# Forming the transposed rows of the first two expert tiles directly with selection matmuls, without the copy to xg and the PE transposes

A Trainium2 kernel in raw Bass, reviewed for correctness before it was run.

## The reference

~~~python
import jax, jax.numpy as jnp
from jax import lax
import numpy as np
D_MODEL = 1024
BATCH = 1
SEQ = 128
DEPTH = 2
DEC_BATCH = 1
DEC_SEQ = 256
PAST_LEN = 128
GRID_W = 64
N_MIXERS = 2
N_HEADS = 16
N_KV_HEADS = 4
HEAD_DIM = D_MODEL // N_HEADS
Q_PER_KV = N_HEADS // N_KV_HEADS
ROPE_THETA = 10000.0
Q_BLOCK = 128
POOL_WINDOWS = (2, 4, 8, 16)
N_POOL_GROUPS = len(POOL_WINDOWS)
POOL_GROUP_DIM = D_MODEL // N_POOL_GROUPS
N_EXPERT_GROUPS = 4
EXPERTS_PER_GROUP = 8
N_EXPERTS = N_EXPERT_GROUPS * EXPERTS_PER_GROUP
TOP_K_IN_GROUP = 2
D_EXPERT = D_MODEL // 4
N_ATTN_LAYERS = (DEPTH + N_MIXERS - 1) // N_MIXERS
N_POOL_LAYERS = DEPTH // N_MIXERS
N_MOD = 6
EPS = 1e-6
kernel_name = "hybrid_diffusion_gqa_pool_hmoe_step"
F32 = jnp.float32
def rms_norm(x, g):
    xf = x.astype(F32)
    y = xf * lax.rsqrt(jnp.mean(xf * xf, axis=-1, keepdims=True) + EPS)
    return (y * g.astype(F32)).astype(x.dtype)
def ada_modulation(cond, w, b):
    m = jax.nn.silu(cond) @ w + b
    m = m.reshape(cond.shape[0], 1, N_MOD, D_MODEL)
    return tuple(m[:, :, i] for i in range(N_MOD))
def modulate(x, g, shift, scale):
    return rms_norm(x, g) * (1.0 + scale) + shift
def grid_rope_tables(length):
    rows = length // GRID_W
    row = jnp.broadcast_to(jnp.arange(rows, dtype=F32)[:, None], (rows, GRID_W)).reshape(-1)
    col = jnp.broadcast_to(jnp.arange(GRID_W, dtype=F32)[None, :], (rows, GRID_W)).reshape(-1)
    axis_dim = HEAD_DIM // 2
    inv_freq = jnp.power(ROPE_THETA, -jnp.arange(0, axis_dim, 2, dtype=F32) / axis_dim)
    ang = jnp.concatenate([row[:, None] * inv_freq, col[:, None] * inv_freq], axis=-1)
    return jnp.cos(ang), jnp.sin(ang)
def apply_grid_rope(x, cos, sin):
    B, L, n, _ = x.shape
    quarter = HEAD_DIM // 4
    xs = x.astype(F32).reshape(B, L, n, 2, 2, quarter)
    x1 = xs[..., 0, :]
    x2 = xs[..., 1, :]
    c = cos.reshape(1, L, 1, 2, quarter)
    s = sin.reshape(1, L, 1, 2, quarter)
    out = jnp.stack([x1 * c - x2 * s, x2 * c + x1 * s], axis=-2)
    return out.reshape(x.shape).astype(x.dtype)
def qkv_projection(h, w_qkv, q_g, k_g):
    B, L, _ = h.shape
    qkv = h @ w_qkv
    nq = N_HEADS * HEAD_DIM
    nk = N_KV_HEADS * HEAD_DIM
    q = qkv[..., :nq].reshape(B, L, N_HEADS, HEAD_DIM)
    k = qkv[..., nq:nq + nk].reshape(B, L, N_KV_HEADS, HEAD_DIM)
    v = qkv[..., nq + nk:].reshape(B, L, N_KV_HEADS, HEAD_DIM)
    return rms_norm(q, q_g), rms_norm(k, k_g), v
def block_attention(q, k, v):
    B, L, _, _ = q.shape
    nb = L // Q_BLOCK
    qb = q.reshape(B, nb, Q_BLOCK, N_KV_HEADS, Q_PER_KV, HEAD_DIM).transpose(1, 0, 2, 3, 4, 5)
    kf = k.astype(F32)
    vf = v.astype(F32)
    scale = HEAD_DIM ** -0.5
    def one_block(qblk):
        s = jnp.einsum('bqkgd,bskd->bkgqs', qblk.astype(F32), kf) * scale
        p = jax.nn.softmax(s, axis=-1)
        return jnp.einsum('bkgqs,bskd->bqkgd', p, vf).astype(v.dtype)
    o = lax.map(one_block, qb)
    return o.transpose(1, 0, 2, 3, 4, 5).reshape(B, L, N_HEADS * HEAD_DIM)
def attn_mixer_context(h, w_qkv, q_g, k_g, w_o):
    q, k, v = qkv_projection(h, w_qkv, q_g, k_g)
    o = block_attention(q, k, v)
    return o @ w_o, k, v
def attn_mixer_latent(h, k_ctx, v_ctx, w_qkv, q_g, k_g, w_o):
    q, k, v = qkv_projection(h, w_qkv, q_g, k_g)
    cos, sin = grid_rope_tables(h.shape[1])
    q = apply_grid_rope(q, cos, sin)
    k = apply_grid_rope(k, cos, sin)
    k_all = jnp.concatenate([k_ctx.astype(k.dtype), k], axis=1)
    v_all = jnp.concatenate([v_ctx.astype(v.dtype), v], axis=1)
    o = block_attention(q, k_all, v_all)
    return o @ w_o
def multi_scale_pool(h, w_pool, scale):
    B, L, D = h.shape
    hf = h.astype(F32)
    csum = jnp.concatenate([jnp.zeros((B, 1, D), F32), jnp.cumsum(hf, axis=1)], axis=1)
    csum = csum.reshape(B, L + 1, N_POOL_GROUPS, POOL_GROUP_DIM)
    win = jnp.array(POOL_WINDOWS, dtype=jnp.int32)
    left = win // 2
    right = win - left - 1
    t = jnp.arange(L, dtype=jnp.int32)[:, None]
    lo = jnp.maximum(t - left, 0)
    hi = jnp.minimum(t + right + 1, L)
    gi = jnp.arange(N_POOL_GROUPS)[None, :]
    window_sum = csum[:, hi, gi] - csum[:, lo, gi]
    mean = window_sum / (hi - lo).astype(F32)[None, :, :, None]
    diff = mean - hf.reshape(B, L, N_POOL_GROUPS, POOL_GROUP_DIM)
    out = jnp.einsum('blgc,gcd->blgd', diff, w_pool.astype(F32)).reshape(B, L, D)
    return (out * scale.astype(F32)).astype(h.dtype)
def hierarchical_moe(h, w_group, w_expert, w_gate, w_up, w_down):
    B, L, D = h.shape
    x = h.reshape(B * L, D)
    xf = x.astype(F32)
    group_logits = xf @ w_group.astype(F32)
    group_prob = jax.nn.softmax(group_logits, axis=-1)
    g_idx = jnp.argmax(group_logits, axis=-1)
    g_w = jnp.take_along_axis(group_prob, g_idx[:, None], axis=1)[:, 0]
    exp_logits = jnp.einsum('td,gde->tge', xf, w_expert.astype(F32))
    sel = jnp.take_along_axis(exp_logits, g_idx[:, None, None], axis=1)[:, 0]
    top_logit, top_j = lax.top_k(sel, TOP_K_IN_GROUP)
    weights = g_w[:, None] * jax.nn.softmax(top_logit, axis=-1)
    e_idx = g_idx[:, None] * EXPERTS_PER_GROUP + top_j
    combine = jnp.sum(jax.nn.one_hot(e_idx, N_EXPERTS, dtype=F32) * weights[..., None], axis=1)
    a = jnp.einsum('td,edf->tef', x, w_gate)
    b = jnp.einsum('td,edf->tef', x, w_up)
    hid = jax.nn.silu(a) * b * combine[:, :, None].astype(x.dtype)
    y = jnp.einsum('tef,efd->td', hid, w_down)
    return y.reshape(B, L, D)
def setup_inputs(seed: int = 0) -> dict:
    key = jax.random.key(seed)
    ks = jax.random.split(key, 24)
    def nrm(k, shape, s):
        return jax.random.normal(k, shape, F32) * s
    dq = (N_HEADS + 2 * N_KV_HEADS) * HEAD_DIM
    return {
        "x_prompt": nrm(ks[0], (BATCH, SEQ, D_MODEL), 1.0),
        "x_sample": nrm(ks[1], (DEC_BATCH, DEC_SEQ, D_MODEL), 1.0),
        "c": nrm(ks[2], (DEC_BATCH, D_MODEL), 1.0),
        "cache_k": nrm(ks[3], (DEC_BATCH, N_ATTN_LAYERS, PAST_LEN, N_KV_HEADS, HEAD_DIM), 1.0),
        "cache_v": nrm(ks[4], (DEC_BATCH, N_ATTN_LAYERS, PAST_LEN, N_KV_HEADS, HEAD_DIM), 1.0),
        "c_ctx": nrm(ks[5], (D_MODEL,), 1.0),
        "norm_mix_g": 1.0 + nrm(ks[6], (DEPTH, D_MODEL), 0.02),
        "norm_ffn_g": 1.0 + nrm(ks[7], (DEPTH, D_MODEL), 0.02),
        "ada_w": nrm(ks[8], (DEPTH, D_MODEL, N_MOD * D_MODEL), D_MODEL ** -0.5),
        "ada_b": nrm(ks[9], (DEPTH, N_MOD * D_MODEL), 0.02),
        "attn_w_qkv": nrm(ks[10], (N_ATTN_LAYERS, D_MODEL, dq), D_MODEL ** -0.5),
        "attn_q_norm": 1.0 + nrm(ks[11], (N_ATTN_LAYERS, HEAD_DIM), 0.02),
        "attn_k_norm": 1.0 + nrm(ks[12], (N_ATTN_LAYERS, HEAD_DIM), 0.02),
        "attn_w_o": nrm(ks[13], (N_ATTN_LAYERS, N_HEADS * HEAD_DIM, D_MODEL), (N_HEADS * HEAD_DIM) ** -0.5),
        "pool_w": nrm(ks[14], (N_POOL_LAYERS, N_POOL_GROUPS, POOL_GROUP_DIM, POOL_GROUP_DIM), POOL_GROUP_DIM ** -0.5),
        "pool_scale": 1.0 + nrm(ks[15], (N_POOL_LAYERS, D_MODEL), 0.1),
        "moe_w_group": nrm(ks[16], (DEPTH, D_MODEL, N_EXPERT_GROUPS), D_MODEL ** -0.5),
        "moe_w_expert": nrm(ks[17], (DEPTH, N_EXPERT_GROUPS, D_MODEL, EXPERTS_PER_GROUP), D_MODEL ** -0.5),
        "moe_w_gate": nrm(ks[18], (DEPTH, N_EXPERTS, D_MODEL, D_EXPERT), D_MODEL ** -0.5),
        "moe_w_up": nrm(ks[19], (DEPTH, N_EXPERTS, D_MODEL, D_EXPERT), D_MODEL ** -0.5),
        "moe_w_down": nrm(ks[20], (DEPTH, N_EXPERTS, D_EXPERT, D_MODEL), D_EXPERT ** -0.5),
    }
def reference(x_prompt, x_sample, c, cache_k, cache_v, c_ctx, norm_mix_g, norm_ffn_g, ada_w, ada_b,
              attn_w_qkv, attn_q_norm, attn_k_norm, attn_w_o, pool_w, pool_scale,
              moe_w_group, moe_w_expert, moe_w_gate, moe_w_up, moe_w_down):
    x = x_prompt
    cond_ctx = c_ctx[None, :]
    new_k_list = []
    new_v_list = []
    for l in range(DEPTH):
        sh1, sc1, g1, sh2, sc2, g2 = ada_modulation(cond_ctx, ada_w[l], ada_b[l])
        h = modulate(x, norm_mix_g[l], sh1, sc1)
        if l % N_MIXERS == 0:
            a = l // N_MIXERS
            m, k, v = attn_mixer_context(h, attn_w_qkv[a], attn_q_norm[a], attn_k_norm[a], attn_w_o[a])
            new_k_list.append(k)
            new_v_list.append(v)
        else:
            p = l // N_MIXERS
            m = multi_scale_pool(h, pool_w[p], pool_scale[p])
        x = x + g1 * m
        h = modulate(x, norm_ffn_g[l], sh2, sc2)
        x = x + g2 * hierarchical_moe(h, moe_w_group[l], moe_w_expert[l], moe_w_gate[l],
                                      moe_w_up[l], moe_w_down[l])
    y_prompt = x
    new_k = jnp.stack(new_k_list, axis=1)
    new_v = jnp.stack(new_v_list, axis=1)
    x = x_sample
    for l in range(DEPTH):
        sh1, sc1, g1, sh2, sc2, g2 = ada_modulation(c, ada_w[l], ada_b[l])
        h = modulate(x, norm_mix_g[l], sh1, sc1)
        if l % N_MIXERS == 0:
            a = l // N_MIXERS
            m = attn_mixer_latent(h, cache_k[:, a], cache_v[:, a], attn_w_qkv[a], attn_q_norm[a],
                                  attn_k_norm[a], attn_w_o[a])
        else:
            p = l // N_MIXERS
            m = multi_scale_pool(h, pool_w[p], pool_scale[p])
        x = x + g1 * m
        h = modulate(x, norm_ffn_g[l], sh2, sc2)
        x = x + g2 * hierarchical_moe(h, moe_w_group[l], moe_w_expert[l], moe_w_gate[l],
                                      moe_w_up[l], moe_w_down[l])
    y_sample = x
    return (y_prompt, y_sample, new_k, new_v)
_drawn_inputs = setup_inputs
def setup_inputs(seed=0):
    import zlib
    import numpy as np
    out = dict(_drawn_inputs(seed))
    spreads = {}
    factors = {'attn_q_norm': 3.36}
    for name, (base, spread) in spreads.items():
        noise = np.random.default_rng([zlib.crc32(name.encode()), seed]).standard_normal(out[name].shape)
        drawn = base * np.exp(spread * noise) if base else spread * noise
        out[name] = __import__('jax').numpy.asarray(drawn.astype(out[name].dtype))
    for name, factor in factors.items():
        out[name] = (out[name] * factor).astype(out[name].dtype)
    return out
~~~

## The kernel before

This version passed the check below.

Parts that the change does not touch are left out, as marked.

~~~python
from contextlib import ExitStack
import numpy as np
import concourse.bass as bass
from concourse import mybir
F32 = mybir.dt.float32
U32 = mybir.dt.uint32
ALU = mybir.AluOpType
ACT = mybir.ActivationFunctionType
AX = mybir.AxisListType
P = 128
D = 1024
KD = D // P
NTOK = 384
TT = NTOK // P
CTX = 128
HEADS, KVH, HD = 16, 4, 64
QKV = (HEADS + 2 * KVH) * HD
NORMED = (HEADS + KVH) * HD
KEYS = 512
NE, NG, EPG = 32, 4, 8
FE = 256
EPS = 1e-6
SCALE = HD ** -0.5
TC = 64
RING = 4
SLOTS = RING + 2
GATES = SLOTS + 1
LARGE = 7
EXTRA = 16
TILES = [(q,) for q in range(GATES)] + [(GATES,)] + [(q,) for q in range(GATES, GATES + LARGE)]
TILES += [(q, q + 1) for q in range(GATES + LARGE, NE, 2)]
NS = len(TILES)
NT = NS + EXTRA
LAST_TILE = [max(s for s in range(NS) if q in TILES[s]) for q in range(NE)]
FIRST_TILE = [min(s for s in range(NS) if q in TILES[s]) for q in range(NE)]
START = [TC * FIRST_TILE[q] + TC // 2 * TILES[FIRST_TILE[q]].index(q) for q in range(NE)]
CAP = [sum(TC // len(tile) for tile in TILES if q in tile) for q in range(NE)]
NBUF = 4
ACH = 512
NCH = 6 * D // ACH
NONE = 4096.0
NMOD = 6 * KD
CONDS = ((0, 0, CTX), (1, CTX, NTOK))
_COLS = {}
# ... lines 45 to 51 left out
NCONST = _n
WINDOWS = (2, 4, 8, 16)
SPAN = P + 8
NBAND = 2 * len(WINDOWS) * SPAN + len(WINDOWS) * CTX
# ... lines 56 to 113 left out
def build(nc, x_prompt, x_sample, c, cache_k, cache_v, c_ctx, norm_mix_g, norm_ffn_g, ada_w, ada_b,
# ... lines 115 to 117 left out
    with ExitStack() as ctx:
        def sb(name, shape, dt=F32):
            return ctx.enter_context(nc.sbuf_tensor(name, shape, dt))
        def sem(name):
            return ctx.enter_context(nc.semaphore(name))
# ... lines 123 to 173 left out
        ADA_AT = [i % 5 for i in range(2 * NCH - 1)] + [TAIL]
        ADA_USE = [ADA_AT[:i + 1].count(ADA_AT[i]) for i in range(2 * NCH)]
        ADA_PRIOR = [max([j for j in range(i) if ADA_AT[j] == ADA_AT[i]], default=-1) for i in range(2 * NCH)]
# ... lines 177 to 188 left out
        BAND_AT = {1: (0, SPAN), 2: (4 * SPAN, SPAN), 0: (8 * SPAN, CTX)}
# ... lines 190 to 200 left out
        SETS = (0, 4, 10, 2 * NCH)
        SET_BANK, VECTOR_BANK = (0, 1, 2), (2, 0, 2)
# ... lines 203 to 206 left out
        IN_X = KD * NTOK // (2 * FE)
        sixth_gu = [xT[:, :, :].rearrange("p k t -> p (k t)"), adas[:, 2:4, :].rearrange("p a n -> p (a n)")]
        sixth_down = flat_h[:, 0:2 * D]
        ROUND = 1.5 * 2 ** 29
# ... lines 211 to 214 left out
        bank = [ctx.enter_context(nc.psum_tensor(f"bank{i}", [P, 512], F32)) for i in range(3)]
        pairs = [ctx.enter_context(nc.psum_tensor(f"bank{i}", [P, 2, 512], F32)) for i in (3, 5)]
        bank += [pair[:, i, :] for pair in pairs for i in range(2)]
        bank.append(ctx.enter_context(nc.psum_tensor("bank7", [P, 512], F32)))
# ... lines 219 to 249 left out
        WIN_DMAS = [16] * RING + [16, 32, 32]
        WOUT_DMAS = [16] * RING + [32, 16]
        EXTRA_SLOT = SLOTS - 1
        LAST_OF_EXTRA_SLOT = NE - 3
# ... lines 254 to 267 left out
        def scattered_all(l, p):
            return 16 * users(l + 1, p, NBUF)
        def users(l, b, n):
            return l * ((NS - b + n - 1) // n)
        xg_mm, xgT_ready, gu_mm, silu_ready, hid_ready, hid_mm, hidT_ready, down_mm, y_ready = map(sem, (
# ... lines 273 to 277 left out
        AFTER_QKV = {g: 3 + g for g in range(1, 9)}
        ADA_STEPS = {1: 12, 2: 13, 3: 14, 4: 15, 5: 16, 7: 17, 9: 18, 11: 19, 13: 20, 15: 21, 16: 22, 17: 23}
        UNITS = [(t, kv, i) for t in (1, 2, 0) for kv in range(KVH) for i in range(2)]
        NU = len(UNITS)
        STEPS = NU + 4
        SIDE = {7: ("q", 0), 8: ("q", 1), 11: ("k", 0)}
        SIDE.update({4 * n + 6: ("o", n) for n in range(NU // 4)})
        SIDE_STEPS = sorted(SIDE)
        QK_NORM_STEP = 3
        MODS_STEP = 4
        WO_STEPS = {19 + d: d for d in range(KD)}
        WO_BANKS = (7, 2)
        QTILES = (1, 2, 0)
        TURNED = (("q", 1, 0), ("q", 1, 1), ("k", 1, 0), ("k", 0, 0), ("k", 2, 0), ("q", 2, 0), ("q", 2, 1))
        TURNED_BANKS = (3, 4, 5, 1, 0, 3, 4)
        PT_BANK, PT3_BANK = 1, 7
        POOL_ORDER = tuple(range(KD))
        POOL_BANKS = (6, 7, 0, 2, 3, 6, 7, 0)
        DIFF_BANKS = (3, 4, 6, 7, 0, 2, 3, 4)
        TILES_BACK = (1, 2, 0)
        RAW_BANKS = (1, 5)
        SUM_BANKS = {1: (6, 7), 2: (3, 4), 0: (0, 2)}
        STAT_BANKS = (6, 4)
        KEEP_BANKS = (1, 5, 3, 0, 1, 3)
        ROW_BANKS = (4, 5, 0, 6, 4, 5)
        FIRST = 2
        FIRST_BANKS = (1, 4)
# ... lines 305 to 310 left out
        def _(sp):
# ... lines 312 to 355 left out
            for l in range(2):
# ... lines 357 to 384 left out
                if l == 0:
                    sp.wait_ge(s_xg[FIRST], 16)
                    sp.dma_start(bands, bands_in).then_inc(s_bands, 16)
                def expert_at(s):
# ... lines 389 to 445 left out
        def _(pool):
            G = nc.gpsimd
# ... lines 448 to 456 left out
            for l in range(2):
# ... lines 458 to 460 left out
                else:
                    pool.wait_ge(mix_mm[2], KD)
                G.memset(xg, 0.0).then_inc(xg_clear, 1)
                G.memset(yout[:, NBUF - 1], 0.0).then_inc(xg_clear, 1)
                pool.wait_ge(idx_ready, l * 2 + 1)
                pool.wait_ge(xg_clear, l * 2 + 2)
                pool.wait_ge(s_rowsout, l * 48 + 48)
                rows = rows_dram[l].rearrange("t (a n) -> (t a) n", a=2)
                res = res_dram[l].rearrange("t (a n) -> (t a) n", a=2)
                def gather(s, b, copied, n, arrived):
# ... lines 471 to 473 left out
                    pool.indirect_dma_start(
                        xg[:, b], None, rows, bass.IndirectOffsetOnAxis(ap=gcur[:, b:b + 1], axis=0),
                        bounds_check=row_limit, oob_is_err=False).then_inc(arrived, 16)
                def scatter(s, p, copied, n, result, m, arrived):
                    G.tensor_copy(scur[:, p, :], sidx[:, bass.ds(s, 1)]).then_inc(copied, 1)
# ... lines 479 to 481 left out
                    pool.indirect_dma_start(
                        res, bass.IndirectOffsetOnAxis(ap=scur[:, p, :], axis=0),
                        yout[:, p], None, bounds_check=res_limit, oob_is_err=False).then_inc(arrived, 16)
                def step(s, b, n, more=True, old=True):
                    if more:
                        pool.wait_ge(xg_mm, l * NS + s + 1)
                        gather(s + NBUF, b, pool_order, n, s_xg[b])
                        n = n + 1
# ... lines 490 to 492 left out
                for b in range(FIRST, NBUF):
                    pool.reg_alu(row_limit, row_limit, 0, ALU.max)
                    pool.indirect_dma_start(
                        xg[:, b], None, rows, bass.IndirectOffsetOnAxis(ap=gidx[:, b:b + 1], axis=0),
                        bounds_check=row_limit, oob_is_err=False).then_inc(s_xg[b], 16)
                pool.wait_ge(idx_ready, l * 2 + 2)
                pool.reg_alu(res_limit, res_limit, 0, ALU.max)
                pool.indirect_dma_start(
                    res, bass.IndirectOffsetOnAxis(ap=sidx[:, NS - 1:NS], axis=0),
                    yout[:, NBUF - 1], None, bounds_check=res_limit, oob_is_err=False).then_inc(s_y[NBUF - 1], 16)
                pool.wait_ge(x_down[l], 1)
                n_extra = pool.value_load(extra_e[0:1, EXTRA:EXTRA + 1], min_val=0, max_val=EXTRA)
# ... lines 505 to 512 left out
                for s in range(NBUF * (loops + 1), NS - 1):
# ... lines 514 to 516 left out
                    if s == (NS - 1) // NBUF * NBUF:
                        with pool.If(n_extra > 0):
                            pool.wait_ge(xg_mm, l * NS + s + 1)
                            gather(NS, 0, x_idx[l], 0, xs_g[l])
                pool.wait_ge(s_y[0], scattered_all(l, 0))
# ... lines 522 to 532 left out
        def _(act):
            A = nc.scalar
# ... lines 535 to 554 left out
            def set_copy(n):
                act.wait_ge(ada_mm, SETS[n + 1])
                A.activation(adas[:, n, :], bank[SET_BANK[n]][:, :], ACT.Copy).then_inc(ada_copied, 1)
            for n in range(6):
                act.wait_ge(xt_mm, n + 1)
                t, q = n // 2, n % 2
                A.activation(xT[:, 4 * q:4 * q + 4, t * P:(t + 1) * P],
                             bank[4 + n % 2][:, :].rearrange("p (k t) -> p k t", k=4), ACT.Copy).then_inc(xt_copied, 1)
            set_copy(0)
            for g in range(9):
                t, n = QTILES[g // 3], g % 3
                act.wait_ge(qkv_mm, g + 1)
                b = bank[5 + g % 3]
                A.activation(qkv[:, t, n * 512:(n + 1) * 512], b[:, :], ACT.Copy).then_inc(qkv_copied, 1)
                w = min(512, NORMED - n * 512)
                if g >= 3:
# ... lines 571 to 591 left out
            for u in range(STEPS):
# ... lines 593 to 619 left out
                if u in SIDE:
                    job = SIDE[u]
                    four = bank[0][:, :].rearrange("p (k t) -> p k t", k=4)
                    if job[0] == "o":
                        t, c2 = UNITS[4 * job[1]][0], job[1] % 2
                        act.wait_ge(pv_mm, job[1] + 1)
                        A.activation(hT[:, 4 * c2:4 * c2 + 4, t * P:(t + 1) * P], four, ACT.Copy).then_inc(o_copied, 1)
                    else:
                        sides += 1
                        act.wait_ge(side_mm, sides)
                        if job[0] == "q":
                            A.activation(qT[:, 4 * job[1]:4 * job[1] + 4, 0:P], four, ACT.Copy).then_inc(side_copied, 1)
                        else:
                            for (parity, kv) in ((0, 0), (1, 0), (0, 1), (1, 1)):
# ... lines 634 to 636 left out
            def norm_act(n):
# ... lines 638 to 644 left out
                act.wait_ge(st_mm, m * 3 + 1)
                A.activation(sums, bank[STAT_BANKS[m]][:, 0:NTOK], ACT.Copy).then_inc(std_ready, 1)
                act.wait_ge(st_mm, m * 3 + 2)
                A.activation(ss[:, 8:11], bank[STAT_BANKS[m]][:, NTOK:NTOK + TT], ACT.Sqrt, scale=1.0 / (32 * D), bias=C("eps"))\
# ... lines 649 to 654 left out
            for l in range(2):
                if l:
# ... lines 657 to 664 left out
                    def raw(n):
                        t, q = TILES_BACK[n // 2], n % 2
                        act.wait_ge(xt_mm, 6 + n + 1)
                        A.activation(xT[:, 4 * q:4 * q + 4, t * P:(t + 1) * P],
                                     bank[RAW_BANKS[n % 2]][:, :].rearrange("p (k t) -> p k t", k=4), ACT.Copy)\
                            .then_inc(xt_copied, 1)
                    square(0)
# ... lines 672 to 685 left out
                def keep(n):
                    t, q = n // 2, n % 2
                    act.wait_ge(x1_mm, l * 6 + n + 1)
                    A.activation(xtok[:, t, q * 512:(q + 1) * 512], bank[KEEP_BANKS[n]][:, :], ACT.Copy).then_inc(x1_copied, 1)
                norm_act(2 * l)
                for n in range(4):
                    keep(n)
                modulate_act(2 * l, l, 4, 3, lambda k: hT[:, k, CTX:NTOK])
                act.wait_ge(lgT_mm, l + 1)
                A.activation(rt[0:NG + NE, 160:160 + NTOK], bank[7][0:NG + NE, 0:NTOK], ACT.Copy).then_inc(lgT_copied, 1)
                keep(4)
                keep(5)
                if l == 0:
                    act.wait_ge(s_out, 32)
                for n in range(6):
                    t, q = n // 2, n % 2
                    act.wait_ge(hb_mm, l * 6 + n + 1)
                    A.activation(rows_out[:, t, 512 * q:512 * q + 512], bank[ROW_BANKS[n]][:, :], ACT.Copy)\
                        .then_inc(hb_copied, 1)
                    if q:
                        act.wait_ge(hb_copied, l * 6 + n + 1)
                        act.dma_start(rows_dram[l][t * P:(t + 1) * P, :], rows_out[:, t, :]).then_inc(s_rowsout, 16)
                act.wait_ge(lg_read, l + 1)
                A.activation(rt[:, 112:124], rt[:, 112:124], ACT.Exp).then_inc(gexp, 1)
                act.wait_ge(apart, l + 1)
                A.activation(rt[:, 136:139], rt[:, 136:139], ACT.Exp).then_inc(texp, 1)
                for n in range(FIRST):
                    act.wait_ge(tab_mm, l * 4 + n + 1)
                    act.wait_ge(xg_clear, l * 2 + 2)
                    A.activation(xg[:, n], bank[FIRST_BANKS[n]][:, :], ACT.Copy).then_inc(texp, 1)
                for n in range(FIRST):
                    act.wait_ge(xg_mm, l * NS + n + 1)
                    act.wait_ge(s_rowsout, l * 48 + 48)
                    A.activation(xgT[:, n], bank[2][:, :], ACT.Copy).then_inc(xgT_ready, 1)
                def silu(s, p, old=True):
                    act.wait_ge(gu_mm, l * NS + s + 1)
                    if old:
                        act.wait_ge(hid_ready, l * NS + s - 1)
                    A.activation(gated[:, p], bank[p][:, 0:P], ACT.Silu).then_inc(silu_ready, 1)
                silu(0, 0, old=False)
                for s in range(1, RING + 2):
                    silu(s, s % 2, old=s > 1)
                loops = (NS - RING - 2) // 2
                with act.Fori(0, loops) as r:
                    for b in range(2):
                        silu(r * 2 + (RING + 2 + b), b)
                for s in range(RING + 2 + 2 * loops, NS):
                    silu(s, s % 2)
                act.wait_ge(x_down[l], 1)
                n_extra = act.value_load(extra_e[0:1, EXTRA:EXTRA + 1], min_val=0, max_val=EXTRA)
                def extra(j):
                    act.wait_ge(x_products[l], j * 3 + 2)
# ... lines 738 to 744 left out
        def _(dve):
            V = nc.vector
# ... lines 747 to 749 left out
            def scale_x(n):
                t = QTILES[n]
                dve.wait_ge(std_x, n + 1)
                order(V.reciprocal(ss[:, 12 + t:13 + t], ss[:, 4 + t:5 + t]))
                V.tensor_scalar(dg[:, t], ident, ss[:, 12 + t:13 + t], None, ALU.mult).then_inc(dgx_ready, 1)
            def turned(n):
                dve.wait_ge(hn_mm, n + 1)
# ... lines 757 to 908 left out
            def router(l):
# ... lines 910 to 927 left out
                dve.wait_ge(cnt_mm, l * 2 + 1)
                over, full = rt[0:NE, 152:153], rt[0:NE, 48:48 + NTOK // TC]
                own, excess, rank = (rt[0:NE, c:c + 1] for c in (153, 154, 155))
                key, above, at_rank, of_place = rt[0:NE, 0:NE], rt[0:NE, 160:192], rt[0:NE, 192:224], rt[0:NE, 156:159]
# ... lines 932 to 941 left out
                order(V.tensor_tensor(excess, bank[3][0:NE, 0:1], rt[0:NE, 157:158], ALU.subtract))
                order(V.tensor_tensor(full, excess.to_broadcast([NE, NTOK // TC]), C("full")[0:NE], ALU.is_gt))
                V.tensor_reduce(over, full, AX.X, ALU.add).then_inc(over_ready, 1)
                dve.wait_ge(cnt_mm, l * 2 + 2)
# ... lines 946 to 959 left out
                order(V.tensor_reduce(slot, rt[:, 256:448].rearrange("p (i e) -> p i e", e=NE), AX.X, ALU.add))
                order(V.tensor_scalar(rounded, slot, 0.5 - TC / 2, ROUND, ALU.add, ALU.add))
                order(V.tensor_scalar(tile_at, rounded, ROUND, None, ALU.subtract))
                order(V.tensor_tensor(place_at, slot, tile_at, ALU.subtract))
                first = rt[:, 12:24].rearrange("p (n i) -> p n i", n=FIRST)
                first_place = rt[:, 24:30].rearrange("p (t n) -> p t n", t=TT)
                of_first = [P, FIRST, 6]
                order(V.tensor_tensor(first, tile_at.unsqueeze(1).to_broadcast(of_first),
                                      C("tiles")[:, 0:FIRST].unsqueeze(2).to_broadcast(of_first), ALU.is_equal))
                order(V.scalar_tensor_tensor(first, place_at.unsqueeze(1).to_broadcast(of_first), 1.0, first, ALU.add, ALU.mult))
                order(V.scalar_tensor_tensor(first_place, first[:, :, 0:3].rearrange("p n t -> p t n"), -1.0,
                                             first[:, :, 3:6].rearrange("p n t -> p t n"), ALU.add, ALU.add))
                to_place = [P, TT, FIRST, TC]
                V.tensor_tensor(dg[:, :, :].rearrange("p t (n c) -> p t n c", n=FIRST),
                                C("place")[:, 0:TC].unsqueeze(1).unsqueeze(1).to_broadcast(to_place),
                                first_place.unsqueeze(3).to_broadcast(to_place), ALU.is_equal).then_inc(slots_ready, 1)
                by_tile, by_place = [P, 6, NT], [P, 6, P]
                dve.wait_ge(hb_mm, l * 6 + 6)
                order(V.tensor_tensor(in_tile, C("tiles").unsqueeze(1).to_broadcast(by_tile),
                                      tile_at.unsqueeze(2).to_broadcast(by_tile), ALU.is_equal))
                V.tensor_tensor(token_at, in_tile, C("token").unsqueeze(2).to_broadcast(by_tile), ALU.mult)\
                    .then_inc(slots_ready, 1)
                V.tensor_tensor(at_place, C("place").unsqueeze(1).to_broadcast(by_place),
                                place_at.unsqueeze(2).to_broadcast(by_place), ALU.is_equal).then_inc(slots_ready, 1)
                V.tensor_tensor(result_at, in_tile, C("assign").unsqueeze(2).to_broadcast(by_tile), ALU.mult)\
                    .then_inc(slots_ready, 1)
                dve.wait_ge(gexp, l + 1)
                dve.wait_ge(apart, l + 1)
                order(V.tensor_reduce(gbest, ge.rearrange("p (t g) -> p t g", t=TT), AX.X, ALU.add))
                dve.wait_ge(texp, l * 3 + 1)
                order(V.tensor_scalar(m1, far, 1.0, None, ALU.add))
                order(V.tensor_tensor(m1, m1, gbest, ALU.mult))
                order(V.reciprocal(wts[:, 0, :], m1))
                order(V.tensor_tensor(wts[:, 1, :], wts[:, 0, :], far, ALU.mult))
                dve.wait_ge(tab_mm, l * 4 + 3)
                V.tensor_scalar(gidx[:, :], bank[3][:, 0:NT], 2.0, C("half"), ALU.mult, ALU.add).then_inc(idx_ready, 1)
                V.tensor_tensor(weight_at, in_tile, wts[:, :, :].rearrange("p k t -> p (k t)").unsqueeze(2).to_broadcast(by_tile),
                                ALU.mult).then_inc(slots_ready, 1)
                V.tensor_scalar(wm[:, :, 1], bank[3][:, 0:NT], CTX - NONE, None, ALU.is_lt)
                count = rt[0:1, 128:128 + EXTRA * NE].rearrange("p (j e) -> p j e", j=EXTRA)
                dve.wait_ge(over_mm, l * 3 + 3)
                order(V.tensor_copy(rt[0:1, 48:80], bank[7][0:1, 160:192]))
                order(V.tensor_tensor(count, rt[0:1, 48:80].unsqueeze(1).to_broadcast([1, EXTRA, NE]),
                                      C("extra")[0:1].unsqueeze(2).to_broadcast([1, EXTRA, NE]), ALU.is_le))
                order(V.tensor_reduce(rt[0:1, 80:80 + EXTRA], count, AX.X, ALU.add))
                order(V.tensor_scalar(rt[0:1, 80:80 + EXTRA], rt[0:1, 80:80 + EXTRA], float(NE - 1), None, ALU.min))
                order(V.tensor_copy(rt[0:1, 80 + EXTRA:81 + EXTRA], rt[0:1, 79:80]))
                V.tensor_copy(extra_e[0:1, :], rt[0:1, 80:81 + EXTRA]).then_inc(x_down[l], 1)
                dve.wait_ge(tab_mm, l * 4 + 4)
                V.tensor_scalar(sidx[:, :], bank[6][:, 0:NT], 2.0, C("half"), ALU.mult, ALU.add).then_inc(idx_ready, 1)
                order(V.tensor_copy(wm[:, :, 0], bank[6][:, NT:2 * NT]))
                last_token, from_block = rt[:, 12:13], rt[:, 0:12]
                order(V.tensor_scalar(last_token, bank[3][:, NS - 1:NS], NONE, None, ALU.add))
                order(V.scalar_tensor_tensor(from_block, C("tiles")[:, 0:12], -0.5, last_token.to_broadcast([P, 12]),
                                             ALU.mult, ALU.add))
                order(V.tensor_tensor(dg[:, :, :].rearrange("p t (a r) -> p (t a) r", r=32),
                                      C("rank").unsqueeze(1).to_broadcast([P, 12, 32]),
                                      from_block.unsqueeze(2).to_broadcast([P, 12, 32]), ALU.is_equal))
            def experts(l):
                def rows_T(s, p, old=True):
                    dve.wait_ge(xg_mm, l * NS + s + 1)
                    if old:
                        dve.wait_ge(gu_mm, l * NS + s - 1)
                    V.tensor_copy(xgT[:, p], bank[2][:, :]).then_inc(xgT_ready, 1)
                def hidden(s, p, old=True):
                    dve.wait_ge(silu_ready, l * NS + s + 1)
# ... lines 1026 to 1033 left out
                def result(s, p, old=True):
# ... lines 1035 to 1041 left out
                    V.scalar_tensor_tensor(yout[:, p], bank[4 + p % 2][:, :], wcur[:, p, 0:1], yout[:, p], ALU.mult, ALU.mult)\
                        .then_inc(y_ready, 1)
                hidden(0, 0, old=False)
                hidden_T(0, 0, old=False)
                dve.wait_ge(gates_mm, l + 1)
                order(V.tensor_copy(glat, bank[7][:, :]))
# ... lines 1048 to 1072 left out
                def extra(j):
                    dve.wait_ge(x_products[l], j * 3 + 1)
                    V.tensor_copy(xgT[:, 0], bank[2][:, :]).then_inc(x_moved[l], 1)
                    dve.wait_ge(x_silu[l], j + 1)
                    V.tensor_tensor(hid[:, 0], bank[0][:, P:2 * P], gated[:, 0], ALU.mult).then_inc(x_moved[l], 1)
# ... lines 1078 to 1143 left out
        def _(pe):
            T = nc.tensor
            pe.wait_ge(s_const, 16)
            pe.wait_ge(s_cond, 32)
            T.transpose(bank[3][:, 0:16], rowsC[:, :], ident[0:16, 0:16]).then_inc(rows_mm, 1)
            def ada(i):
                n = set_of(i)
# ... lines 1151 to 1182 left out
            T.transpose(bank[3][:, 0:40], rowsA[:, :], ident[0:40, 0:40])
            T.transpose(bank[3][:, 64:160], rowsB[:, :], ident[0:96, 0:96]).then_inc(rows_mm, 1)
            def raw(n):
                t, q = n // 2, n % 2
# ... lines 1187 to 1344 left out
            def norm_pe(n):
# ... lines 1346 to 1364 left out
                pe.wait_ge(root_ready, m + 1)
                T.matmul(stat[:, 0:NTOK], ones, dg[:, :, :].rearrange("p t n -> p (t n)"),
                         start=True, stop=True).then_inc(st_mm, 1)
            for l in range(2):
# ... lines 1369 to 1382 left out
                for t in range(TT):
                    last = T.transpose(bank[7][:, t * 36:(t + 1) * 36], rt[0:NG + NE, 160 + t * P:160 + (t + 1) * P],
                                       ident[0:NG + NE, 0:NG + NE])
                last.then_inc(lg_mm, 1)
                def rows_by_token(n):
# ... lines 1388 to 1390 left out
                    for k in range(4):
                        last = T.transpose(bank[ROW_BANKS[n]][:, k * P:(k + 1) * P], hT[:, 4 * q + k, t * P:(t + 1) * P], ident)
                    last.then_inc(hb_mm, 1)
                for n in range(6):
# ... lines 1395 to 1403 left out
                for t in range(TT):
                    rest = rt[:, 160 + 96 * 3:256 + 96 * 3] if t == 0 else \
                        both[:, t - 1].unsqueeze(1).to_broadcast([P, TT - t, NE])
                    last = T.matmul(bank[6][:, t * NE:TT * NE], ones if t else upper, rest, start=t == 0, stop=t == TT - 1,
                                    skip_group_check=True)
                last.then_inc(cnt_mm, 1)
                pe.wait_ge(over_ready, l * 2 + 1)
                for i in range(2):
                    T.matmul(bank[2][:, i * NE:(i + 1) * NE], rt[0:NE, 156 + i:157 + i].to_broadcast([NE, P]), ident[0:NE, 0:NE],
                             start=True, stop=True)
                T.matmul(bank[2][:, 2 * NE:3 * NE], C("expert")[0:NE].to_broadcast([NE, P]), rt[0:NE, 192:224],
                         start=True, stop=True).then_inc(over_mm, 1)
                T.matmul(bank[7][:, 128:128 + NE], rt[0:NE, 158:159].to_broadcast([NE, P]), ident[0:NE, 0:NE], start=True, stop=False)
                pe.wait_ge(over_ready, l * 2 + 2)
                T.matmul(bank[7][:, 128:128 + NE], rt[0:NE, 152:153].to_broadcast([NE, P]), C("later")[0:NE],
                         start=False, stop=True).then_inc(over_mm, 1)
                busy(8)
                pe.wait_ge(slots_ready, l * 5 + 1)
                pe.wait_ge(hb_copied, l * 6 + 6)
                for n in range(FIRST):
                    for t in range(TT):
                        for a in range(2):
                            last = T.matmul(bank[FIRST_BANKS[n]][64 * a:64 * a + 64, :], dg[:, t, TC * n:TC * (n + 1)],
                                            rows_out[:, t, a * 512:(a + 1) * 512], start=t == 0, stop=t == TT - 1,
                                            skip_group_check=True)
                    last.then_inc(tab_mm, 1)
                def token_table():
                    pe.wait_ge(slots_ready, l * 5 + 3)
                    for i in range(6):
                        last = T.matmul(bank[3][:, 0:NT], at_place[:, i], token_at[:, i], start=i == 0, stop=i == 5)
                    last.then_inc(tab_mm, 1)
                    for m, sel in enumerate((upper, ident)):
                        last = T.matmul(bank[7][0:32, 160:160 + NE], rt[0:NE, 152:153].to_broadcast([NE, 32]), sel[0:NE, 0:NE],
                                        start=m == 0, stop=m == 1)
                    last.then_inc(over_mm, 1)
                def result_table():
                    pe.wait_ge(slots_ready, l * 5 + 5)
                    for i in range(6):
                        last = T.matmul(bank[6][:, 0:2 * NT], at_place[:, i], result_weight[:, :, i], start=i == 0, stop=i == 5)
                    last.then_inc(tab_mm, 1)
                def gate_rows():
                    for b, cond in ((7, 1), (6, 0)):
                        for a in range(2):
                            for j in range(4):
                                last = T.matmul(bank[b][64 * a:64 * a + 64, j * P:(j + 1) * P],
                                                mod(l, 5, 4 * a + j, cond).to_broadcast([P, 64]), ident,
                                                start=True, stop=True, skip_group_check=True)
                    last.then_inc(gates_mm, 1)
                def rows_T(s, q, old=True):
                    if s < FIRST:
                        pe.wait_ge(texp, l * 3 + 2 + s)
                    else:
                        pe.wait_ge(s_xg[q], 16 * (users(l, q, NBUF) + s // NBUF + 1 - (l + 1 if q < FIRST else 0)))
                    if old:
                        pe.wait_ge(xgT_ready, l * NS + s)
                    rows_T_mm(q).then_inc(xg_mm, 1)
                def rows_T_mm(q):
                    for i in range(4):
                        last = T.transpose(bank[2][:, i * P:(i + 1) * P], xg[:, q, i * P:(i + 1) * P], ident)
                    return last
                def weights_wait(s, arrived, dmas):
                    n = len(dmas)
                    for q in TILES[s]:
                        b = q % n
                        split = 16 if b == 3 and dmas is WIN_DMAS else 0
                        pe.wait_ge(arrived[b], dmas[b] * (l * len(range(b, NE, n)) + q // n + 1) + split)
                def gate_up(s, p, old=True):
                    pe.wait_ge(xgT_ready, l * NS + s + 1)
                    weights_wait(s, s_win, WIN_DMAS)
                    if old:
                        pe.wait_ge(hid_ready, l * NS + s - 1)
# ... lines 1475 to 1489 left out
                def gate_up_mm(p, slots, steps=range(KD)):
                    m = TC // len(slots)
                    xk = xgT[:, p].rearrange("p (i a c) -> p i a c", i=4, a=2)
                    for k in steps:
                        for a in range(2):
                            for h, b in enumerate(slots):
                                last = T.matmul(bank[p][64 * a + m * h:64 * a + m * (h + 1), 0:2 * P],
                                                xk[:, k % 4, k // 4, m * h:m * (h + 1)],
                                                gate_up_of(b, k)[:, :, a * P:(a + 1) * P], start=k == 0, stop=k == KD - 1,
                                                skip_group_check=True)
                    return last
                def hidden_T(s, p, old=True):
                    pe.wait_ge(hid_ready, l * NS + s + 1)
                    if old:
                        pe.wait_ge(hidT_ready, l * NS + s)
                    T.transpose(turned_hidden(s), hid[:, p], ident).then_inc(hid_mm, 1)
                def residual(t):
                    for a, b in enumerate(SUM_BANKS[t]):
                        T.matmul(bank[b][:, :], ident, xtok[:, t, a * 512:(a + 1) * 512], start=True, stop=False,
                                 skip_group_check=True)
                def down(s, p, old=True):
                    pe.wait_ge(hidT_ready, l * NS + s + 1)
# ... lines 1512 to 1517 left out
                        return more_down[j]
                    return (ring[:, b, 2 * KD * FE:] if b < RING else sixth_down)[:, j * D:(j + 1) * D]
                def down_products(p, slots):
                    m = TC // len(slots)
                    for j in range(2):
                        for a in range(2):
                            for h, b in enumerate(slots):
                                last = T.matmul(bank[4 + p][64 * a + m * h:64 * a + m * (h + 1), :],
                                                hidT[:, p, 64 * j + m * h:64 * j + m * (h + 1)],
                                                down_of(b, j)[:, a * 512:(a + 1) * 512], start=j == 0, stop=j == 1,
                                                skip_group_check=True)
                    return last
                def step(s):
                    gate_up(s, s % 2, old=s >= 2)
                    if s + 1 < NS:
                        rows_T(s + 1, (s + 1) % NBUF)
                    down(s - 1, (s - 1) % 2, old=s >= 3)
                    hidden_T(s, s % 2)
                rows_T(0, 0, old=False)
                token_table()
                gate_up(0, 0, old=False)
                rows_T(1, 1)
                result_table()
                pe.wait_ge(mods_ready, 3 + 2 * l)
                hidden_T(0, 0, old=False)
                gate_rows()
                pe.wait_ge(x1_copied, l * 6 + 6)
                for s in range(1, NS - 1):
                    step(s)
                pe.wait_ge(x_down[l], 1)
                n_extra = pe.value_load(extra_e[0:1, EXTRA:EXTRA + 1], min_val=0, max_val=EXTRA)
                residual(TILES_BACK[0])
                down(NS - 2, (NS - 2) % 2)
                gate_up(NS - 1, (NS - 1) % 2)
                hidden_T(NS - 1, (NS - 1) % 2)
                pe.wait_ge(y_ready, l * NS + NS - 1)
                residual(TILES_BACK[1])
                residual(TILES_BACK[2])
                down(NS - 1, (NS - 1) % 2)
                def extra(j):
# ... lines 1558 to 1564 left out
                    pe.wait_ge(x_moved[l], j * 6 + 2)
                    T.transpose(bank[3][:, 0:P], hid[:, 0], ident).then_inc(x_products[l], 1)
                    pe.wait_ge(x_moved[l], j * 6 + 3)
                    down_products(0, [EXTRA_SLOT]).then_inc(x_down[l], 1)
# ... lines 1569 to 1574 left out
                for t in TILES_BACK:
                    for a, b in enumerate(SUM_BANKS[t]):
                        half = slice(64 * a, 64 * a + 64)
                        T.matmul(bank[b][:, :], dg[half, t], yout[half, (NS - 1) % NBUF], start=False, stop=False,
                                 skip_group_check=True)
                for t in TILES_BACK:
                    pe.wait_ge(s_xin[t][1], l * 16 + 16)
                    for a, b in enumerate(SUM_BANKS[t]):
                        last = T.matmul(bank[b][:, :], ident, parts[t][:, 1, a * 512:(a + 1) * 512], start=False, stop=True,
                                        skip_group_check=True)
                    last.then_inc(sum_mm, 1)
                if l == 0:
                    pe.wait_ge(mods_ready, 4)
                    COLUMNS = {1: (CTX, CTX + SPAN), 2: (NTOK - SPAN, NTOK), 0: (0, CTX)}
                    def window(k, n):
                        t = TILES_BACK[n]
                        a, b = COLUMNS[t]
                        return T.matmul(bank[DIFF_BANKS[k]][:, a:b], xtok[:, t, k * P:(k + 1) * P], band(t, k // 2),
                                        start=n == 0, stop=n == 2, skip_group_check=True)
                    def raw(n):
                        t, q = TILES_BACK[n // 2], n % 2
# ... lines 1596 to 1633 left out
_INS = ["x_prompt", "x_sample", "c", "cache_k", "cache_v", "c_ctx", "norm_mix_g", "norm_ffn_g", "ada_w", "ada_b",
        "attn_w_qkv", "attn_q_norm", "attn_k_norm", "attn_w_o", "pool_w", "pool_scale", "router",
        "moe_w_in", "moe_w_out"]
_OUTS = [(1, CTX, D), (1, NTOK - CTX, D), (1, 1, CTX, KVH, HD), (1, 1, CTX, KVH, HD)]
# ... lines 1638 to 1651 left out
def kernel(**inputs):
# ... lines 1653 to 1659 left out
    args = [nc.dram_tensor(n, a.shape, F32, kind="ExternalInput").ap() for n, a in arrays.items()]
    args += [nc.dram_tensor(f"out_{i}", s, F32, kind="ExternalOutput").ap() for i, s in enumerate(_OUTS)]
    args += [[nc.dram_tensor(f"{n}{l}", s, F32, kind="Internal").ap() for l in range(2)]
# ... lines 1663 to 1667 left out
~~~

## The change

The first two expert tiles are picked out of `rows_out` by one-hot matmuls rather than gathered from DRAM. The new version makes `rows_out` the stationary operand and `dg` the moving one, so the product arrives already transposed. ScalarE then writes it straight into `xgT` with two strided copies, one per half of the model dimension. This removes two copies into `xg`, eight PE transposes and two copies out of bank 2 from the start of each expert phase, and the semaphore counts are adjusted to match.

~~~diff
--- before.py
+++ after.py
@@ -708,16 +708,14 @@
                 act.wait_ge(lg_read, l + 1)
                 A.activation(rt[:, 112:124], rt[:, 112:124], ACT.Exp).then_inc(gexp, 1)
                 act.wait_ge(apart, l + 1)
                 A.activation(rt[:, 136:139], rt[:, 136:139], ACT.Exp).then_inc(texp, 1)
-                for n in range(FIRST):
-                    act.wait_ge(tab_mm, l * 4 + n + 1)
-                    act.wait_ge(xg_clear, l * 2 + 2)
-                    A.activation(xg[:, n], bank[FIRST_BANKS[n]][:, :], ACT.Copy).then_inc(texp, 1)
-                for n in range(FIRST):
-                    act.wait_ge(xg_mm, l * NS + n + 1)
-                    act.wait_ge(s_rowsout, l * 48 + 48)
-                    A.activation(xgT[:, n], bank[2][:, :], ACT.Copy).then_inc(xgT_ready, 1)
+                act.wait_ge(s_rowsout, l * 48 + 48)
+                for a in range(2):
+                    act.wait_ge(tab_mm, l * 4 + a + 1)
+                    A.activation(xgT.rearrange("p b (i a c) -> p i a b c", i=4, a=2)[:, :, a],
+                                 bank[FIRST_BANKS[a]][:, :].rearrange("p (i b c) -> p i b c", i=4, b=2), ACT.Copy)\
+                        .then_inc(xgT_ready, 1)
                 def silu(s, p, old=True):
                     act.wait_ge(gu_mm, l * NS + s + 1)
                     if old:
                         act.wait_ge(hid_ready, l * NS + s - 1)
@@ -985,9 +983,9 @@
                     .then_inc(slots_ready, 1)
                 dve.wait_ge(gexp, l + 1)
                 dve.wait_ge(apart, l + 1)
                 order(V.tensor_reduce(gbest, ge.rearrange("p (t g) -> p t g", t=TT), AX.X, ALU.add))
-                dve.wait_ge(texp, l * 3 + 1)
+                dve.wait_ge(texp, l + 1)
                 order(V.tensor_scalar(m1, far, 1.0, None, ALU.add))
                 order(V.tensor_tensor(m1, m1, gbest, ALU.mult))
                 order(V.reciprocal(wts[:, 0, :], m1))
                 order(V.tensor_tensor(wts[:, 1, :], wts[:, 0, :], far, ALU.mult))
@@ -1419,15 +1417,16 @@
                          start=False, stop=True).then_inc(over_mm, 1)
                 busy(8)
                 pe.wait_ge(slots_ready, l * 5 + 1)
                 pe.wait_ge(hb_copied, l * 6 + 6)
-                for n in range(FIRST):
-                    for t in range(TT):
-                        for a in range(2):
-                            last = T.matmul(bank[FIRST_BANKS[n]][64 * a:64 * a + 64, :], dg[:, t, TC * n:TC * (n + 1)],
-                                            rows_out[:, t, a * 512:(a + 1) * 512], start=t == 0, stop=t == TT - 1,
-                                            skip_group_check=True)
+                for a in range(2):
+                    for i in range(4):
+                        for t in range(TT):
+                            last = T.matmul(bank[FIRST_BANKS[a]][:, i * P:(i + 1) * P],
+                                            rows_out[:, t, (4 * a + i) * P:(4 * a + i + 1) * P], dg[:, t],
+                                            start=t == 0, stop=t == TT - 1)
                     last.then_inc(tab_mm, 1)
+                T.matmul(bank[0][:, 0:P], ident, ident, start=True, stop=True).then_inc(xg_mm, 2)
                 def token_table():
                     pe.wait_ge(slots_ready, l * 5 + 3)
                     for i in range(6):
                         last = T.matmul(bank[3][:, 0:NT], at_place[:, i], token_at[:, i], start=i == 0, stop=i == 5)
@@ -1449,12 +1448,9 @@
                                                 mod(l, 5, 4 * a + j, cond).to_broadcast([P, 64]), ident,
                                                 start=True, stop=True, skip_group_check=True)
                     last.then_inc(gates_mm, 1)
                 def rows_T(s, q, old=True):
-                    if s < FIRST:
-                        pe.wait_ge(texp, l * 3 + 2 + s)
-                    else:
-                        pe.wait_ge(s_xg[q], 16 * (users(l, q, NBUF) + s // NBUF + 1 - (l + 1 if q < FIRST else 0)))
+                    pe.wait_ge(s_xg[q], 16 * (users(l, q, NBUF) + s // NBUF + 1 - (l + 1 if q < FIRST else 0)))
                     if old:
                         pe.wait_ge(xgT_ready, l * NS + s)
                     rows_T_mm(q).then_inc(xg_mm, 1)
                 def rows_T_mm(q):
@@ -1532,12 +1528,11 @@
                     if s + 1 < NS:
                         rows_T(s + 1, (s + 1) % NBUF)
                     down(s - 1, (s - 1) % 2, old=s >= 3)
                     hidden_T(s, s % 2)
-                rows_T(0, 0, old=False)
                 token_table()
+                pe.wait_ge(xgT_ready, l * NS + 2)
                 gate_up(0, 0, old=False)
-                rows_T(1, 1)
                 result_table()
                 pe.wait_ge(mods_ready, 3 + 2 * l)
                 hidden_T(0, 0, old=False)
                 gate_rows()
~~~

## The check

The check is the build for the chip, then a run in the instruction-level simulator with its race detector on. The run must end, and the outputs must be finite and agree with the reference within bounds. The ways it can end:

A. it passes
B. a data race: two accesses to the same memory (SBUF, PSUM or DRAM) that nothing orders, a PSUM bank conflict among them
C. a semaphore race: a wait that different increments can meet, or an increment or clear that is not ordered with a wait and can change what the wait sees
D. deadlock or hang: instructions wait on each other for ever, whether the build finds the cycle, the simulator stops, or the run times out
E. NaN or inf turns up in an output or on the way
F. wrong values: finite, but they differ from the reference by more than the check allows
G. a read of memory that was never written or still holds another tile's data, or an access out of bounds
H. the build refuses the kernel: no space, an operand or instruction that the hardware rules do not allow, or a check of the builder such as low-precision accumulation
I. the chip stops the program with an error

## The review, before the run

**Layout.** The old path gave `xgT[p, b, (i a c)]` = feature `a*512 + i*128 + p` of place `c` in tile `b`. The new product for `(a, i)` takes columns `(4*a+i)*P` of `rows_out` as lhsT and `dg[:, t]`, columns `(n c)`, as rhs. The output view `p i a b c` sliced at `a` is `[P,4,2,64]`, and the bank view `p (i b c)` is the same shape. `gate_up_mm` reads `xk[:, k % 4, k // 4]`, which agrees. Safe.

**Numerics.** One-hot fp32 products over three token tiles, as before. Empty places give zero.

**PSUM groups.** Each bank holds four groups of 128 columns, each finished over `t` before the next starts. A later start clears written bits, not finished data. Safe.

**Banks.**
- PE passes `hb_copied, l*6+6` before writing banks 1, 4 and 0. That wait covers ACT's row copies and, by ACT order, the earlier `keep` copies.
- Banks 1 and 4 are next written by `gate_up(1)` and `down(0)`, after `pe.wait_ge(xgT_ready, l * NS + 2)`.
- The extra identity matmul into bank 0 precedes `gate_up(0)` on PE, and no visible reader uses bank 0 then.

**Counts, NS = 24.**
- `tab_mm`: 2+1+1 = 4 per layer, as before.
- `texp`: 1 per layer, and DVE now waits `l + 1`.
- `xg_mm`: 2 from the identity matmul plus 22 from `rows_T(2..23)` = 24.
- `xgT_ready`: 2 from ACT plus 22 from DVE = 24. DVE's third needs `rows_T(2)`, which waits for `l*NS+2`, so the two sources are ordered.
- `then_inc(xg_mm, 2)` on a matmul is unusual; the Trainium skill's main page gives compute increments as 1. The builder could object, but this is a small risk.

**Early release of `xg`.** Tiles 0 and 1 no longer use `xg[:, 0:2]`. Pool may gather tiles 4 and 5 there once `xg_mm` moves, having itself waited for `xg_clear`, `idx_ready` and `s_rowsout`. Safe.

**Deadlock.** The exps precede ACT's new waits. PE's selection matmuls need only `slots_ready` and `hb_copied`. `token_table` no longer waits for ACT's copies. No cycle found.

**Least trusted: the `a = 0` write of `xgT`.** The old code placed `act.wait_ge(s_rowsout, l * 48 + 48)` immediately before writing `xgT`, and the new code keeps it. `s_rowsout` counts the DMAs that read `rows_out`. Since `xgT` is not filled from DRAM here, the natural reason for that wait is that `xgT` shares bytes with `rows_out`. The declarations are not shown, so this is an inference.

PE also reads `rows_out`. In the old code ACT's `xgT` write waited on `xg_mm, l*NS+n+1`, signalled by a transpose that PE issued after all twelve selection matmuls, so every read was finished. The new loop waits only for `tab_mm, l*4+a+1`. At `a = 0` that is the twelfth of 24 matmuls. The other twelve, which read `rows_out[:, t, 512:1024]` for all three `t`, may still be running.

The `a = 0` copy writes both `b` halves, columns `512*b + 128*i + 0..63`. If `xgT`'s 1024 columns lie contiguously inside `rows_out`, half of them fall in columns 512–1023 of some `t`. ACT would then overwrite stationary operands not yet loaded. `s_rowsout` orders only the DMA reads, and no semaphore orders the write after the `a = 1` reads. The race detector would report SBUF write against read; the values would also be at risk. Waiting for `tab_mm, l*4+2` before the first copy would close it.

It passes only if `xgT` is disjoint from the upper halves of `rows_out`, which the kept wait makes doubtful.

Chances: A 0.27, B 0.58, C 0.02, D 0.02, E 0.01, F 0.03, G 0.01, H 0.05, I 0.01.

Forecast: B.

## The result

The version failed with a data race.

~~~text
RaceCondition: Single-core race (core 0)
WRITE(qkv) without proper synchronization with prior op READ(qkv) which is PE instruction #782, but this WRITE is only synchronized with PE instructions through #780.
Prior Instruction I-5896 :  PE Matmult out=[dt.float32@bank3_set+512:[[1024, 128], [1, 128]]] in=[dt.float32@dg_set+128:[[384, 128], [1, 128]], dt.float32@qkv_set+1536:[[4608, 128], [1, 128]]] start_tensor_calc=False stop_tensor_calc=False tile_size=(128, 128) tile_position=(0, 0) 
Current Instruction I-3027 : ACT Activation wait:S[tab_mm]>=1 out=[dt.float32@qkv_set+1600:[[4608, 128], [128, 4], [512, 2], [1, 64]]] in=[dt.float32@bank1_set:[[512, 128], [1, 512]], 0, 1, 0] func=ActivationFunctionType.Copy  update:S[xgT_ready]++1
~~~

## The repair

A later version passed the same check. Against the failing version:

~~~diff
--- before.py
+++ after.py
@@ -705,19 +705,19 @@
                     if q:
                         act.wait_ge(hb_copied, l * 6 + n + 1)
                         act.dma_start(rows_dram[l][t * P:(t + 1) * P, :], rows_out[:, t, :]).then_inc(s_rowsout, 16)
                 act.wait_ge(lg_read, l + 1)
                 A.activation(rt[:, 112:124], rt[:, 112:124], ACT.Exp).then_inc(gexp, 1)
                 act.wait_ge(apart, l + 1)
                 A.activation(rt[:, 136:139], rt[:, 136:139], ACT.Exp).then_inc(texp, 1)
                 act.wait_ge(s_rowsout, l * 48 + 48)
                 for a in range(2):
-                    act.wait_ge(tab_mm, l * 4 + a + 1)
+                    act.wait_ge(tab_mm, l * 4 + FIRST)
                     A.activation(xgT.rearrange("p b (i a c) -> p i a b c", i=4, a=2)[:, :, a],
                                  bank[FIRST_BANKS[a]][:, :].rearrange("p (i b c) -> p i b c", i=4, b=2), ACT.Copy)\
                         .then_inc(xgT_ready, 1)
                 def silu(s, p, old=True):
                     act.wait_ge(gu_mm, l * NS + s + 1)
                     if old:
                         act.wait_ge(hid_ready, l * NS + s - 1)
                     A.activation(gated[:, p], bank[p][:, 0:P], ACT.Silu).then_inc(silu_ready, 1)
                 silu(0, 0, old=False)
~~~

## Why

The fault is the pairing of `act.wait_ge(tab_mm, l * 4 + a + 1)` with the copy into `xgT` that follows it, at `a = 0`. The message shows that `rows_out` and `xgT` both lie in the buffer `qkv`.

**The reader.** Its inputs are `dg_set+128`, which is `dg[:, 1]`, and `qkv_set+1536`. Its output is `bank3_set+512`, the second half of the pair that starts at bank 3, so it is bank 4. `FIRST_BANKS = (1, 4)` makes this `a = 1`, and the output starts at column 0, so `i = 0`, with `t = 1`. The operand is `rows_out[:, 1, 512:640]`. Element 1536 equals 1024 + 512, so the address fits `rows_out` starting at element 0 of `qkv` with 1024 columns per `t`.

**The writer.** It reads `bank1_set` after `S[tab_mm]>=1`, so it is `l = 0`, `a = 0`. Slice `a = 0` has offset 0 in the rearranged view, so `xgT` starts at element 1600. The pattern `[128, 4], [512, 2], [1, 64]` writes 1600 + 128i + 512b + 0..63.

**The overlap.** The reader covers 1536..1663 and the writer's first run covers 1600..1663. For `t = 1` the `a = 1` reads cover 1536 + 128i to 1663 + 128i, and each shares its upper 64 columns with the `b = 0` writes. The `t = 0` reads end at 1023 and the `t = 2` reads start at 2560, while the write ends at 2559. Four of the twelve `a = 1` matmuls therefore conflict with the write.

**The order.** Each half takes 4 × 3 = 12 matmuls, and only the twelfth carries `last.then_inc(tab_mm, 1)`. The wait for 1 covers PE work through that matmul, which the tool calls #780. The next matmul is `i = 0, t = 0`, and the one after it is `i = 0, t = 1`, which fits #782. Nothing else orders the copy after it. `act.wait_ge(s_rowsout, l * 48 + 48)` covers only the DMAs that read `rows_out`.

The old code had no such gap. ACT's copy into `xgT` waited for `xg_mm`, which the transposes in `rows_T(0, 0, old=False)` raised after PE had issued all the selection matmuls. The change removed that indirect order along with the transposes.

**The repair.** One line changes, to `act.wait_ge(tab_mm, l * 4 + FIRST)`. With `FIRST = 2` the wait is 2 in the first layer and 6 in the second. The twenty-fourth selection matmul of the layer gives that count, so both copies follow every read of `rows_out` in the pair of loops. This is a true order and a cure.

At `a = 1` the old expression already gave `l * 4 + 2`, so behaviour changes only at `a = 0`. The price is that the first copy no longer overlaps the second half's matmuls. `FIRST` counts tiles and the loop counts halves; both happen to be 2.

The rest of the change stays as it was, including `.then_inc(xg_mm, 2)`, the `texp` count and the new `xgT_ready` wait. The repaired version passed with them.

**Not settled.** The declarations of `rows_out` and `xgT` are left out, so their layout rests on the message's addresses. The report names only the first layer. The second uses the same lines, but no report for it is shown. Whether the simulated values were damaged is not shown either.

## On a chip

Harm is possible: if ACT's write lands before PE has loaded one of the four conflicting stationary operands, `t = 1` tokens in the first tiles get wrong features, and no skill page names an error that would report it. That rests on the overlapping addresses and on the Trainium skill's big-picture architecture page, which calls unsynchronised concurrent access to the same memory a real hazard. Whether PE would win the race every time was not run.

## The review in hindsight

The review named the fault and the right letter. Two steps decided it. It took the kept line `act.wait_ge(s_rowsout, l * 48 + 48)` as a sign that `xgT` shares bytes with `rows_out`, since that is the natural reason to wait for DMA reads there. It then counted `tab_mm` at `a = 0` as "the twelfth of 24 matmuls".

It also compared with the old `xg_mm` wait and saw which reads that wait had covered. Its proposed cure, waiting for `tab_mm, l*4+2` first, is what the repair does.

Its estimate that half the written columns fall in columns 512–1023 of some `t` matches the addresses: the `b = 0` half lands there in `t = 1`. It was also right that the other twelve matmuls may still be running. The addresses add that only the four with `t = 1` overlap the write, which the printed lines without the declarations could not show. Its side doubt about `then_inc(xg_mm, 2)` came to nothing: the repaired version keeps it and passes.

## What to carry to other kernels

When a change removes an instruction, list what its semaphore ordered besides its own data; here a transpose's increment also proved that earlier matmuls had finished reading a shared buffer. When a loop is split so that one engine starts on the first part early, check that its output does not overlap inputs of the parts still to run. A wait that the dataflow does not explain, such as one on DMA reads before a write to another name, is a hint that two names share bytes.
